# A change to a kernel

A Trainium2 kernel in raw Bass. Each change is traced through the code before it is run; then its result is given, and at the end why.

## The inputs

From the reference program:

~~~python
D_MODEL = 1024
BATCH = 1
SEQ = 256
DEPTH = 2
GRID_W = 64
CTX_LEN = 256
N_BRANCH = 4
BRANCH_WIDTH = 256
POOL_WIDTH = 256
POOL_GROUPS = 4
POOL_GROUP_DIM = POOL_WIDTH // POOL_GROUPS
POOL_WINDOWS = (2, 4, 8, 16)
NA_HEADS = 4
NA_HEAD_DIM = 64
NA_WIDTH = NA_HEADS * NA_HEAD_DIM
NA_ROWS = 8
NA_COLS = 16
DIFF_HEADS = 4
DIFF_HEAD_DIM = 32
DIFF_QK_WIDTH = DIFF_HEADS * 2 * DIFF_HEAD_DIM
DIFF_V_WIDTH = DIFF_HEADS * 2 * DIFF_HEAD_DIM
MLA_HEADS = 4
MLA_NOPE_DIM = 64
MLA_ROPE_DIM = 32
MLA_V_DIM = 64
MLA_Q_RANK = 256
MLA_KV_RANK = 128
FFN_HIDDEN = 2816
N_ADA = 9
ROPE_BASE = 10000.0
Q_BLOCK = 128
NORM_EPS = 1e-6
NEG_INF = -1e30
MIX_SPLITS = (POOL_WIDTH, NA_WIDTH, NA_WIDTH, NA_WIDTH, DIFF_QK_WIDTH, DIFF_QK_WIDTH, DIFF_V_WIDTH, MLA_Q_RANK, MLA_KV_RANK, MLA_ROPE_DIM, N_BRANCH * D_MODEL)
MIX_IN_WIDTH = sum(MIX_SPLITS)
kernel_name = 'hybrid_pool_na_diff_mla_dit_block'
~~~

The reference program's inputs, by name, type and shape:

~~~text
x: float32 [1, 256, 1024]
c: float32 [1, 1024]
ctx: float32 [1, 256, 1024]
c_ctx: float32 [1024]
ada_w: float32 [2, 1024, 9216]
ada_b: float32 [2, 9216]
norm_g: float32 [2, 3, 1024]
ffn_w_in: float32 [2, 2, 1024, 5632]
ffn_w_out: float32 [2, 2, 2816, 1024]
mix_w_in: float32 [2, 1024, 6304]
pool_w: float32 [2, 4, 64, 64]
pool_scale: float32 [2, 256]
na_rpb: float32 [2, 4, 15, 31]
diff_lambda: float32 [2, 4, 32]
diff_subln_g: float32 [2, 64]
mla_q_norm_g: float32 [2, 256]
mla_kv_norm_g: float32 [2, 128]
mla_w_qb: float32 [2, 256, 384]
mla_w_kvb: float32 [2, 128, 512]
branch_w_out: float32 [2, 4, 256, 1024]
mix_w_out: float32 [2, 1024, 1024]
final_norm_g: float32 [1024]
~~~

## The kernel

This version passes the check below. Parts that the changes do not touch are left out, as marked.

~~~python
from contextlib import ExitStack
import numpy as np
import concourse.bass as bass
from concourse import mybir
F32 = mybir.dt.float32
F32R = mybir.dt.float32r
ALU = mybir.AluOpType
ACT = mybir.ActivationFunctionType
AX_X = mybir.AxisListType.X
P = 128
D = 1024
KT = D // P
LAT = 256
CTX = 256
TOK = LAT + CTX
DEPTH = 2
# ... lines 17 to 19 left out
GRID_W = 64
NA_ROWS, NA_COLS = 8, 16
RPB_ROWS, RPB_COLS = 2 * NA_ROWS - 1, 2 * NA_COLS - 1
GRID_ROWS = LAT // GRID_W
RPB_USED = 2 * GRID_ROWS - 1
# ... lines 25 to 39 stand in the diff
    [("nq", c, 256 + c * P) for c in range(2)]
    + [("nk", c, 512 + c * P) for c in range(2)]
# ... lines 42 to 47 stand in the diff
POOL_BR, NA_BR, DIFF_BR, MLA_BR = range(4)
OUT_PARTS = ((0, 8), (8, 8), (16, 6))
ADA_GROUP = 256
ADA_GROUPS = 3 * D // ADA_GROUP
ADA_SLOTS = 2 * ADA_GROUPS
ADA_ROWS = 4
ADA0_PLACES = 7
ADA0_FIRST = 2 * D // ADA_GROUP
def mixing_stages():
    def gated(br):
        out = []
        for half in range(2):
            out += [("gate", br, 4 * half + n) for n in range(4)] + [("branch", br, half)]
        return out
    def ada(first, last):
        return [("ada", n) for n in range(first, last)]
# ... lines 64 to 70 stand in the diff
        (MLA_BR, woven([("proj", n) for n in range(len(PROJ_NA))] + gated(DIFF_BR), ada(8, 16))),
        (NA_BR, woven(gated(MLA_BR), ada(16, 24))),
# ... lines 73 to 76 left out
def slot_bases():
    base, at = {}, 0
# ... lines 79 to 96 left out
    half, quarter = ROT // 2, ROT // 4
# ... lines 98 to 100 left out
    perm = np.zeros((P, P), np.float32)
# ... lines 102 to 111 left out
    ones = np.ones((P, P), np.float32)
    j = np.arange(P) % GRID_W
    start = np.clip(j - NA_COLS // 2, 0, GRID_W - NA_COLS)[:, None]
    key = np.arange(GRID_W)[None, :]
# ... lines 116 to 131 left out
def build(nc, stack, t):
# ... lines 133 to 135 left out
    def sem(name):
        return stack.enter_context(nc.semaphore(name))
    raw = sb("w_raw", [P, RING, KT, P])
    w_hi = sb("w_hi", [P, RING, KT, P], F32R)
    w_lo = sb("w_lo", [P, RING, KT, P], F32R)
    h = sb("h", [P, KT, TOK])
    xh = sb("xh", [P, KT, TOK], F32R)
    xl = sb("xl", [P, KT, TOK], F32R)
    work = sb("work", [P, 4, TOK])
    silu, prod = work[:, 0:2, :], work[:, 2:4, :]
    bias = work[:, :, :].rearrange("p h (b i k) -> p h b i k", b=2, i=GRID_ROWS)
    ssq = sb("ssq", [P, TOK])
    sq = sb("sq", [P, 2, TOK])
    rstd = sb("rstd", [P, TOK])
    tab = sb("tab", [P, 2 * LAT + 4 * P + GRID_W + 2])
    cos, sin = tab[:, 0:LAT], tab[:, LAT:2 * LAT]
    perm, ident, blocks, ones = [tab[:, 2 * LAT + n * P:2 * LAT + (n + 1) * P] for n in range(4)]
# ... lines 153 to 157 left out
    mods = sb("mods", [P, 2, 24, 2])
# ... lines 159 to 162 left out
    def view(name, unit, n, dt=F32):
# ... lines 164 to 166 left out
    feat = {("dq", 0): 0, ("dq", 1): 1, ("dk", 0): 2, ("dk", 1): 3,
            ("nq", 0): 0, ("nq", 1): 1, ("nk", 0): 2, ("nk", 1): 3,
            ("qa", 0): 16, ("qa", 1): 17, ("kva", 0): 18, ("kr", 0): 19}
    tok_unit = {"dv": 4, "nv": 4, "mv": 14, "pool": 30}
    MQ, MK, U_PT, U_P, U_Y, U_MACC = 6, 10, 16, 20, 24, 30
    y_h = view("y_h", 26, 2, F32R)
    y_l = view("y_l", 28, 2, F32R)
    m_h = view("m_h", 0, 8, F32R)
    m_l = view("m_l", 8, 8, F32R)
    def unit(n):
        return arena[:, n, :]
    def token_major(what):
        u = tok_unit[what]
        return arena[:, u:u + 2, :].rearrange("p a (t c) -> p (a t) c", c=256)
# ... lines 181 to 184 left out
    norm_tmp = [unit(40 + n) for n in range(4)]
    pool_mat = arena[:, 32:36, :].rearrange("p g (t n) -> p g t n", t=2)
    pooled = arena[:, 36:38, :]
# ... lines 188 to 193 left out
    w_qb = silu.rearrange("p a n -> p (a n)")[:, 0:768].rearrange("p (k n) -> p k n", k=2)
    w_kvb = prod[:, 0, :]
    w_pool = prod[:, 1, 0:256].rearrange("p (g n) -> p g n", g=2)
    rpb_rows = nc.dram_tensor("rpb_rows", [DEPTH, 4, RPB_USED, GRID_W, RPB_COLS], F32).ap()
    ps = stack.enter_context(nc.psum_tensor("ps", [P, 8, TOK], F32))
    SUM_BANK, PT_BANK, O_BANK, S_BANKS = 6, 4, 5, 3
# ... lines 200 to 208 left out
    def pool_scale_col(l, p):
        return cols[:, P + 88 + 2 * l + p:P + 89 + 2 * l + p]
    def q_g_col(l, p):
        return cols[:, P + 92 + 2 * l + p:P + 93 + 2 * l + p]
    def kv_g_col(l):
        return cols[:, P + 96 + l:P + 97 + l]
# ... lines 215 to 224 left out
        return small[:, 24 + comp % 8:25 + comp % 8]
    def exp_inv(comp):
# ... lines 227 to 232 stand in the diff
    w_hi_ready, w_lo_ready = sem("w_hi_ready"), sem("w_lo_ready")
    w_used = sem("w_used")
    in_loaded, rows_loaded, tab_loaded, lam_loaded = sem("in_loaded"), sem("rows_loaded"), sem("tab_loaded"), sem("lam_loaded")
    consts_set, eps_set, ssq_reset = sem("consts_set"), sem("eps_set"), sem("ssq_reset")
    xt_ready, xt_copied = sem("xt_ready"), sem("xt_copied")
    cols_t_ready, cols_ready, cond_ready, s4_ready = sem("cols_t_ready"), sem("cols_ready"), sem("cond_ready"), sem("s4_ready")
    lam_step, lam_exp, lam_bc, lam_ready = sem("lam_step"), sem("lam_exp"), sem("lam_bc"), sem("lam_ready")
    ada0_rows_ready, ada_rows_copied = sem("ada0_rows_ready"), sem("ada_rows_copied")
# ... lines 241 to 247 stand in the diff
    proj_ready = sem("proj_ready")
    pooled_t, pooled_ready, pool_y_t, y_pool_ready = sem("pooled_t"), sem("pooled_ready"), sem("pool_y_t"), sem("y_pool_ready")
    msq_ready, msum_ready, mstd_ready, mrstd_ready, mnorm_ready = [sem(n) for n in ("msq_ready", "msum_ready", "mstd_ready", "mrstd_ready", "mnorm_ready")]
    rot_ready, rope_step = sem("rot_ready"), sem("rope_step")
    mla_t, mla_ready, kr_spread, mrot_ready = [sem(n) for n in ("mla_t", "mla_ready", "kr_spread", "mrot_ready")]
    score_ready, biased, max_step, max_ready = [sem(n) for n in ("score_ready", "biased", "max_step", "max_ready")]
    exp_ready, inv_step, probs_ready = [sem(n) for n in ("exp_ready", "inv_step", "probs_ready")]
    probs_t, probs_t_copied, attn_t, attn_ready = [sem(n) for n in ("probs_t", "probs_t_copied", "attn_t", "attn_ready")]
    dsq_ready, dsum_ready, dstd_ready, dinv_ready, dnorm_ready = [sem(n) for n in ("dsq_ready", "dsum_ready", "dstd_ready", "dinv_ready", "dnorm_ready")]
    y_h_ready, y_l_ready = sem("y_h_ready"), sem("y_l_ready")
# ... lines 258 to 265 left out
    def query_tokens(l):
        return TOK if l < DEPTH - 1 else LAT
    def halves(n):
        return [(0, slice(0, LAT)), (1, slice(LAT, TOK))][:n // LAT]
# ... lines 270 to 287 left out
    PROJ_ALL = PROJ_SLOTS + len(PROJ_NA)
    def stage_events(l, k):
        items = stages[k][1]
        slot = base[l, 1, "mix"] + sum(len(it) for _, it in stages[:k])
        us = stage_units[l][k]
        done = 0
        events = []
        for n in range(len(us) + 1):
# ... lines 296 to 298 left out
            for m in range(done, upto):
                events.append(("item", slot + m, items[m]))
            done = upto
# ... lines 302 to 308 stand in the diff
        return events
    def bank_uses(l):
        uses, tanhs, gates, projs = {}, 32 * l, 32 * l, PROJ_ALL * l + PROJ_SLOTS
# ... lines 312 to 318 stand in the diff
                elif e[0] == "item" and e[2][0] == "gate":
                    tanhs += 1
                    uses[e[2]] = (order, tanh_ready, tanhs)
# ... lines 322 to 333 left out
    uses = [bank_uses(l) for l in range(DEPTH)]
    use_at = [{v[0]: v for v in uses[l].values()} for l in range(DEPTH)]
    def stream_bank(l, key):
        return 6 + uses[l][key][0] % 2
    def bank_free(eng, l, key):
        order = uses[l][key][0]
        if order >= 2:
            _, reader, count = use_at[l][order - 2]
            eng.wait_ge(reader, count)
    def steps(eng, iters, body_slots, body, peel=False):
# ... lines 344 to 441 left out
        for tt in range(2):
# ... lines 443 to 446 left out
    def _(pool):
# ... lines 448 to 459 left out
        for half in range(2):
            pool.dma_start(rows[98:100, 1, half * 64:half * 64 + 64], t["diff_subln_g"]).then_inc(rows_loaded, 16)
        pool.dma_start(tab[:, :], t["tables"]).then_inc(tab_loaded, 16)
        pool.dma_start(lam_row[:, 0:256], t["diff_lambda"].rearrange("l q d -> (l q d)").rearrange("(a n) -> a n", a=1)).then_inc(lam_loaded, 16)
        for l in range(DEPTH):
            for hd in range(4):
                first = NA_ROWS - GRID_ROWS
                src = t["na_rpb"][l, hd, first:first + RPB_USED, :].unsqueeze(1).to_broadcast([RPB_USED, GRID_W, RPB_COLS])
# ... lines 468 to 478 stand in the diff
            pool.dma_start(w_qb, t["mla_w_qb"][l].rearrange("(k p) n -> p k n", p=P)).then_inc(mix_loaded, 16)
            pool.dma_start(w_kvb, t["mla_w_kvb"][l]).then_inc(mix_loaded, 16)
            pool.memset(w_pool, 0.0).then_inc(consts_set, 1)
            pool.wait_ge(consts_set, l + 1)
            for g in range(4):
# ... lines 484 to 490 stand in the diff
                                  offset=(l * 4 + hd) * RPB_USED * GRID_W * RPB_COLS
                                  + (GRID_ROWS - 1 - r) * GRID_W * RPB_COLS + NA_COLS - 1,
                                  ap=[[RPB_COLS - 1, GRID_W], [GRID_W * RPB_COLS, GRID_ROWS], [1, GRID_W]])
                    pool.dma_start(bias[r % 2 * 64:r % 2 * 64 + 64, hd, r // 2], src).then_inc(bias_loaded, 16)
# ... lines 495 to 509 left out
    def _(pe):
# ... lines 511 to 523 left out
        def three_passes(dst, hi, lo, mh, ml, first, last):
            pe.matmul(dst, lo, mh, start=first, stop=False)
            pe.matmul(dst, hi, ml, start=False, stop=False)
            return pe.matmul(dst, hi, mh, start=False, stop=last)
        def slot_products(b, i, body_slots, s, dst, mh, ml, kt=KT, first=True, last=True):
            at = (b + s) % RING
            pe.wait_ge(w_lo_ready, i * body_slots + (b + s + 1))
            for k in range(kt):
                mm = three_passes(dst, w_hi[:, at, k, :], w_lo[:, at, k, :], mh(k), ml(k),
                                  first and k == 0, last and k == kt - 1)
            mm.then_inc(w_used, 1)
# ... lines 535 to 548 left out
        def first_ada(first, last):
# ... lines 550 to 555 left out
            for m in range(first, last):
# ... lines 557 to 560 left out
                for k in range(KT):
                    mm = pe.matmul(ps[0:2, ADA0_BANKS[m % 2], 0:ADA_GROUP], sc[:, :, k], ada0[:, place, k, :],
                                   start=(k == 0), stop=(k == KT - 1))
                mm.then_inc(ada0_used, 1)
                if m > first:
                    columns(m - 1)
            columns(last - 1)
# ... lines 568 to 573 stand in the diff
            b = base[l, sub, "in"]
            def pair(i, p):
                for s in (2 * p, 2 * p + 1):
                    slot_products(b, i, 4, s, ps[:, s, 0:n], lambda k: xh[:, k, 0:n], lambda k: xl[:, k, 0:n])
            def body(i):
                for p in range(2):
# ... lines 580 to 592 stand in the diff
            b = base[l, sub, "out"]
            u = update_index(l, sub)
            per = out_slots(l, sub)
            def out_body(i):
# ... lines 597 to 614 left out
                if per == 6 and c == 3:
                    mm = ada_columns(3 * l + sub + 1, i, 5, 0)
                    if i == 1:
# ... lines 618 to 698 stand in the diff
                k0 = LAT if is_ctx else 0
                for j, cc in enumerate(comp_at[l, n]):
# ... lines 701 to 735 left out
            def item(slot, it):
# ... lines 737 to 740 left out
                elif it[0] == "branch":
# ... lines 742 to 744 left out
                    for c in range(4):
                        key = ("branch", br, 4 * it[2] + c)
                        bank_free(pe, l, key)
                        for k in range(2):
                            mm = three_passes(ps[:, stream_bank(l, key), 0:nt], w_hi[:, at, 4 * k + c, :], w_lo[:, at, 4 * k + c, :],
                                              y_h[:, k, 0:nt], y_l[:, k, 0:nt], k == 0, k == 1)
                        mm.then_inc(branch_t if c < 3 else w_used, 1)
# ... lines 752 to 764 stand in the diff
                        if n + 1 in mine:
                            scores(n + 1)
                        transposes(n)
                        if n % 2 == 0 and n > mine[0]:
                            values(n - 1)
                    elif e[0] == "item":
# ... lines 771 to 776 stand in the diff
                            pe.wait_ge(dsq_ready, 2 * l + p + 1)
                            pe.matmul(ps[:, stream_bank(l, ("subnorm", p)), 0:nt], blocks, sq[:, p, 0:nt],
# ... lines 779 to 782 left out
            for i in range(2):
                for s in range(4):
                    at = (b + s) % RING
# ... lines 786 to 799 left out
        for l in range(DEPTH):
            for sub in range(3):
                norm_sum(3 * l + sub, tokens(l, sub))
                if (l, sub) == (0, 0):
                    pe.wait_ge(mods_ready, 1)
                    first_ada(ADA0_FIRST, ADA_GROUPS)
                    pe.wait_ge(gates_ready, 1)
                if sub != 1:
# ... lines 808 to 816 stand in the diff
            for k in range(KT):
                pe.wait_ge(fin_ready, k + 1)
                mm = pe.transpose(ps[:, 2 * tt + k // 4, k % 4 * P:(k % 4 + 1) * P], norm_tmp_final(k)[:, tt * P:(tt + 1) * P], ident)
                if k % 4 == 3:
                    mm.then_inc(fin_t, 1)
    @block.scalar
    def _(act):
        def split(b, i, body_slots, s):
            at = (b + s + AHEAD) % RING
# ... lines 826 to 854 left out
        def first_ada(first, last):
            for m in range(first, last):
# ... lines 857 to 859 left out
                act.copy(ada0_rows[m % 2], ps[0:2, ADA0_BANKS[m % 2], 0:ADA_GROUP]).then_inc(ada_rows_copied, 1)
        first_ada(0, ADA0_FIRST)
        def copy_ada_rows(used, bank):
            act.wait_ge(w_used, used)
            act.copy(ada_rows, ps[0:ADA_ROWS, bank, 0:ADA_GROUP]).then_inc(ada_rows_copied, 1)
        def root(dst, src, width):
            return act.activation(dst, src, ACT.Sqrt, bias=eps_col, scale=1.0 / width)
# ... lines 867 to 872 stand in the diff
                return
            if q == 0:
# ... lines 875 to 882 stand in the diff
            def body(i):
                for p in range(2):
                    split(b, i, 4, 2 * p)
                    act.wait_ge(w_used, i * 4 + (b + 2 * p + 1))
# ... lines 887 to 897 left out
            per = out_slots(l, sub)
            def out_body(i):
                for c in range(4):
                    for part in range(per):
                        maybe_split(b, i, 4 * per, per * c + part)
                        if per == 6 and part % 2 == 1 and (3 * c + part // 2) % 2 == 1:
                            copy_ada_rows(i * 24 + (b + per * c + part), 0)
                    squares(u, i, 4, c, n)
            steps(act, 2, 12, out_body, peel=(l, sub) == (DEPTH - 1, 2))
# ... lines 907 to 947 stand in the diff
                width = CTX if is_ctx else TOK
                scale = {DIFF_BR: 32 ** -0.5, MLA_BR: 96 ** -0.5, NA_BR: 1.0}[br]
                for cc in comp_at[l, m]:
# ... lines 951 to 953 left out
                    act.activation(unit(U_P + cc % 4)[:, 0:width], ps[:, cc % S_BANKS, 0:width], ACT.Exp,
                                   bias=exp_bias(cc), scale=scale, accum_out=exp_sum(cc)).then_inc(exp_ready, 1)
# ... lines 956 to 966 left out
            def copy_out(m):
# ... lines 968 to 971 left out
                act.wait_ge(y_l_ready, 4 * l + branch_order.index(br))
                act.copy(y[r:r + 64, hd // 2, q0:q0 + LAT], ps[r:r + 64, O_BANK, 0:LAT]).then_inc(attn_ready, 1)
            def item(slot, it):
                split(slot, 0, 0, 0)
                if it[0] == "ada" and it[1] % 2 == 1:
# ... lines 977 to 983 stand in the diff
                    if count > 4:
                        act.wait_ge(gated, (count - 1) // 4 * 4)
                    act.activation(tanh_buf[it[2] % 4][:, 0:n], ps[:, stream_bank(l, it), 0:n], ACT.Tanh, scale=0.5).then_inc(tanh_ready, 1)
            for k in range(len(stages)):
                mine = stage_units[l][k]
                if mine:
                    exps(mine[0])
                for e in stage_events(l, k):
# ... lines 992 to 1000 left out
                    elif e[0] == "close":
                        copy_out(mine[-1])
                        if k == 0:
# ... lines 1004 to 1009 stand in the diff
                            root(sq[:, p, 0:n], ps[:, stream_bank(l, ("subnorm", p)), 0:n], 64).then_inc(dstd_ready, 1)
                    elif e[0] == "split":
# ... lines 1012 to 1015 left out
                        act.wait_ge(w_used, base[l, 1, "mix"] + sum(len(items) for _, items in stages[:k]))
# ... lines 1017 to 1037 left out
        for tt in range(2):
# ... lines 1039 to 1042 left out
    def _(dve):
# ... lines 1044 to 1098 left out
        def norm(l, sub):
            q, n = 3 * l + sub, tokens(l, sub)
            m = mods[:, q % 2]
            dve.wait_ge(mods_ready, q + 1)
            dve.wait_ge(std_ready, q + 1)
            dve.reciprocal(rstd[:, 0:n], rstd[:, 0:n]).then_inc(rstd_ready, 1)
# ... lines 1105 to 1124 stand in the diff
            tile = i * 4 + c
            dve.wait_ge(w_used, used)
            hk = h[:, bass.ds(tile, 1), :].rearrange("p a n -> p (a n)")
            for w, cols_of in halves(n):
                gate = m[:, bass.ds(tile + 16, 1), w:w + 1].rearrange("p a n -> p (a n)")
                last = dve.scalar_tensor_tensor(out=hk[:, cols_of], in0=ps[:, bank, cols_of], scalar=gate,
# ... lines 1131 to 1168 left out
        rope = [0]
        def rotate(dst, partner, rows_of):
            a, c = sq[rows_of, 0, 0:LAT], sq[rows_of, 1, 0:LAT]
            dve.tensor_tensor(a, partner, sin[rows_of, :], ALU.mult).then_inc(rope_step, 1)
            dve.tensor_tensor(c, dst, cos[rows_of, :], ALU.mult).then_inc(rope_step, 1)
            rope[0] += 2
            dve.wait_ge(rope_step, rope[0])
            rope[0] += 1
# ... lines 1177 to 1211 stand in the diff
                width = CTX if is_ctx else TOK
                for cc in comp_at[l, m]:
                    bank = ps[:, cc % S_BANKS, 0:width]
# ... lines 1215 to 1267 left out
            for k in range(len(stages)):
# ... lines 1269 to 1272 left out
                for e in stage_events(l, k):
# ... lines 1274 to 1279 left out
                    elif e[0] == "subnorm":
                        for p in range(2):
                            dve.wait_ge(dstd_ready, 2 * l + p + 1)
                            dve.reciprocal(sq[:, p, 0:n], sq[:, p, 0:n]).then_inc(dinv_ready, 1)
# ... lines 1284 to 1290 stand in the diff
                dve.wait_ge(m_h_ready, l * KT + c + 1)
                dve.tensor_tensor(m_l[:, c, 0:n], unit(U_MACC + c)[:, 0:n], m_h[:, c, 0:n], ALU.subtract).then_inc(m_l_ready, 1)
# ... lines 1293 to 1344 left out
~~~

## The check

Each version is built for the chip and then run in the instruction-level simulator with its race detector on. The run must end, and the outputs must be finite and agree with the reference within bounds. A version can fail by a data race, a semaphore race, a deadlock, NaN or inf, wrong values, a read of memory that it has not written, or a refusal by the build. The simulator fills memory that was never written with NaN and refuses most reads of bytes that still belong to an earlier tile. The race detector takes semaphore waits and drains, with what follows from them, as order. Queue order serves between TensorE's matmuls and transposes, except in the row-tile case below; on another engine it does not order a compute instruction's write after an earlier compute instruction's read, whatever the distance. It also counts as data races, when nothing orders them, two engines on one PSUM bank and 32-partition quadrant, reads included; two matmuls from different row tiles of one tiling mode into one bank and quadrant; and two Pool instructions in which different Q7 cores both read or both write the same 16 partitions, the cores being counted from each operand's start partition. A wait on an engine's compute instruction covers its earlier compute instructions. Most reads of SBUF or PSUM bytes last written under another tensor's name are refused, padding included.

## Change 1, to the kernel above

~~~diff
--- before.py
+++ after.py
@@ -25,15 +25,16 @@
 POOL_WINDOWS = (2, 4, 8, 16)
 ROT = 32
 ROPE_STEPS = 3 * (5 + 4)
+POOL_TILES = (2, 5, 7)
 LAM_INIT = [0.8 - 0.6 * float(np.exp(-0.3 * l)) for l in range(DEPTH)]
 RING = 4
 AHEAD = 3
 PROJ = (
-    [("pool", c, c * P) for c in range(2)]
-    + [("qa", c, 1792 + c * P) for c in range(2)]
+    [("qa", c, 1792 + c * P) for c in range(2)]
     + [("kva", 0, 2048), ("kr", 0, 2176)]
     + [("dq", c, 1024 + c * P) for c in range(2)]
     + [("dk", c, 1280 + c * P) for c in range(2)]
+    + [("pool", c, c * P) for c in range(2)]
     + [("dv", c, 1536 + c * P) for c in range(2)]
 )
 PROJ_NA = (
@@ -42,6 +43,7 @@
     + [("nv", c, 768 + c * P) for c in range(2)]
 )
 PROJ_SLOTS = len(PROJ)
+ROTATED = [("dq", 0), ("dq", 1), ("dk", 0), ("dk", 1), ("kr", 0)]
 GATE_COL = 2208
 TOKEN_MAJOR = ("pool", "dv", "nv")
 QUERY_ONLY = ("pool", "qa", "dq", "nq")
@@ -64,7 +66,10 @@
     def woven(a, b):
         out = []
         for n, x in enumerate(a):
-            out += [x] + b[n * len(b) // len(a):(n + 1) * len(b) // len(a)]
+            out += [x]
+            if x[0] == "proj" and PROJ_NA[x[1]][:2] == ("nv", 0):
+                continue
+            out += b[len([y for y in out if y in b]):(n + 1) * len(b) // len(a)]
         return out
     return [
         (DIFF_BR, woven(gated(POOL_BR), ada(0, 8))),
@@ -227,6 +232,18 @@
         return small[:, 32 + comp % 8:33 + comp % 8]
     def exp_inv2(comp):
         return small[:, 40 + comp % 8:41 + comp % 8]
+    def scaled_ready(eng, q, k):
+        if k in POOL_TILES:
+            eng.wait_ge(pool_scaled, q * len(POOL_TILES) + POOL_TILES.index(k) + 1)
+        else:
+            eng.wait_ge(dve_scaled, q * (KT - len(POOL_TILES)) + k - len([j for j in POOL_TILES if j < k]) + 1)
+    def scale_tile(eng, q, k, n, done):
+        if k >= 4:
+            eng.wait_ge(xl_ready, q * KT + k - 3)
+        for w, cols_of in halves(n):
+            last = eng.scalar_tensor_tensor(out=norm_tmp[k % 4][:, cols_of], in0=h[:, k, cols_of],
+                                            scalar=mods[:, q % 2, 8 + k, w:w + 1], in1=rstd[:, cols_of], op0=ALU.mult, op1=ALU.mult)
+        last.then_inc(done, 1)
     def norm_tmp_final(k):
         return unit(8 + k // 2)[:, k % 2 * LAT:(k % 2 + 1) * LAT]
     w_loaded = [sem(f"w_loaded{s}") for s in range(RING)]
@@ -241,7 +258,8 @@
     ada_cols_ready, mod_step, mods_ready, gates_ready = [sem(n) for n in ("ada_cols_ready", "mod_step", "mods_ready", "gates_ready")]
     h_ready, sq_ready, ssq_ready = sem("h_ready"), sem("sq_ready"), sem("ssq_ready")
     sums_ready, std_ready, rstd_ready = sem("sums_ready"), sem("std_ready"), sem("rstd_ready")
-    xn_ready, xm_ready, xh_ready, xl_ready = sem("xn_ready"), sem("xm_ready"), sem("xh_ready"), sem("xl_ready")
+    dve_scaled, pool_scaled = sem("dve_scaled"), sem("pool_scaled")
+    xh_ready, xl_ready = sem("xh_ready"), sem("xl_ready")
     silu_ready, prod_ready, hid_h_ready, hid_l_ready = sem("silu_ready"), sem("prod_ready"), sem("hid_h_ready"), sem("hid_l_ready")
     mix_loaded, pool_loaded, bias_loaded, bias_ready = sem("mix_loaded"), sem("pool_loaded"), sem("bias_loaded"), sem("bias_ready")
     rpb_stored = sem("rpb_stored")
@@ -302,7 +320,9 @@
         if us:
             events.append(("close",))
         first_item = next(m for m, e in enumerate(events) if e[0] == "item")
-        if k == 1:
+        if k == 0:
+            events[first_item + 1:first_item + 1] = [("pool_y",)]
+        elif k == 1:
             events[first_item + 1:first_item + 1] = [("subnorm",), ("split",)]
         elif k > 1:
             events[first_item:first_item] = [("split",)]
@@ -312,7 +332,11 @@
         order = 0
         for k in range(len(stages)):
             for e in stage_events(l, k):
-                if e[0] == "subnorm":
+                if e[0] == "pool_y":
+                    for p in range(2):
+                        uses["pool_y", p] = (order, y_pool_ready, l + 1)
+                        order += 1
+                elif e[0] == "subnorm":
                     for p in range(2):
                         uses["subnorm", p] = (order, dstd_ready, 2 * l + p + 1)
                         order += 1
@@ -468,11 +492,10 @@
                 pool.dma_start(rpb_rows[l, hd], src).then_inc(rpb_stored, 16)
         pool.wait_ge(rpb_stored, 16 * 4 * DEPTH)
         def norm(q, n):
+            pool.wait_ge(mods_ready, q + 1)
             pool.wait_ge(rstd_ready, q + 1)
-            for k in range(KT):
-                if k >= 2:
-                    pool.wait_ge(xm_ready, q * KT + k - 1)
-                pool.tensor_tensor(norm_tmp[k % 2][:, 0:n], h[:, k, 0:n], rstd[:, 0:n], ALU.mult).then_inc(xn_ready, 1)
+            for k in POOL_TILES:
+                scale_tile(nc.gpsimd, q, k, n, pool_scaled)
         for l in range(DEPTH):
             norm(3 * l, tokens(l, 0))
             norm(3 * l + 1, tokens(l, 1))
@@ -484,7 +507,7 @@
                 r = g % 2 * 64
                 pool.dma_start(w_pool[r:r + 64, g // 2, r:r + 64], t["pool_w"][l, g]).then_inc(pool_loaded, 16)
             pool.dma_start(pool_mat, t["pool_mats"]).then_inc(pool_loaded, 16)
-            pool.wait_ge(mla_t, 10 * (l + 1))
+            pool.wait_ge(pool_y_t, l + 1)
             for hd in range(4):
                 for r in range(GRID_ROWS):
                     src = bass.AP(tensor=rpb_rows.tensor,
@@ -568,6 +591,17 @@
         def norm_sum(q, n):
             pe.wait_ge(ssq_ready, KT * (q + 1))
             pe.matmul(ps[:, SUM_BANK, 0:n], ones, ssq[:, 0:n], start=True, stop=True).then_inc(sums_ready, 1)
+        def first_slots(q, b, banks, n):
+            for k in range(KT):
+                pe.wait_ge(xl_ready, q * KT + k + 1)
+                for s in range(2):
+                    if k == 0:
+                        pe.wait_ge(w_lo_ready, b + s + 1)
+                    at = (b + s) % RING
+                    mm = three_passes(ps[:, banks[s], 0:n], w_hi[:, at, k, :], w_lo[:, at, k, :],
+                                      xh[:, k, 0:n], xl[:, k, 0:n], k == 0, k == KT - 1)
+                    if k == KT - 1:
+                        mm.then_inc(w_used, 1)
         def ffn_phase(l, sub, f):
             n = tokens(l, sub)
             q = update_index(l, sub) - 1
@@ -580,13 +614,7 @@
                     if not isinstance(i, int):
                         pe.wait_ge(prod_ready, i * 2 + (f * HT + p - 1))
                     pair(i, p)
-            at = b % RING
-            pe.wait_ge(w_lo_ready, b + 1)
-            for k in range(KT):
-                pe.wait_ge(xl_ready, q * KT + k + 1)
-                mm = three_passes(ps[:, 0, 0:n], w_hi[:, at, k, :], w_lo[:, at, k, :], xh[:, k, 0:n], xl[:, k, 0:n], k == 0, k == KT - 1)
-            mm.then_inc(w_used, 1)
-            slot_products(b, 0, 4, 1, ps[:, 1, 0:n], lambda k: xh[:, k, 0:n], lambda k: xl[:, k, 0:n])
+            first_slots(q, b, (0, 1), n)
             pair(0, 1)
             with pe.Fori(1, HT // 2) as i:
                 body(i)
@@ -618,81 +646,92 @@
                         mm.then_inc(ada_cols_ready, 1)
             for i in range(2):
                 out_body(i)
-        def project(l, slot, what, bank):
+        def project(l, slot, what, banks):
             n = query_tokens(l) if what in QUERY_ONLY else TOK
-            if what in TOKEN_MAJOR:
-                at = slot % RING
-                pe.wait_ge(w_lo_ready, slot + 1)
-                for tt in range(n // P):
-                    dst, tokens_of = ps[:, bank, tt * P:(tt + 1) * P], slice(tt * P, (tt + 1) * P)
-                    for k in range(KT):
-                        mm = three_passes(dst, xh[:, k, tokens_of], xl[:, k, tokens_of],
-                                          w_hi[:, at, k, :], w_lo[:, at, k, :], k == 0, k == KT - 1)
-                mm.then_inc(w_used, 1)
-            else:
-                slot_products(slot, 0, 0, 0, ps[:, bank, 0:n], lambda k: xh[:, k, 0:n], lambda k: xl[:, k, 0:n])
+            if what not in TOKEN_MAJOR:
+                slot_products(slot, 0, 0, 0, ps[:, banks[0], 0:n], lambda k: xh[:, k, 0:n], lambda k: xl[:, k, 0:n])
+                return
+            at = (slot - 1) % RING
+            pe.wait_ge(w_lo_ready, slot + 1)
+            per = n // P // 2
+            for tt in range(n // P):
+                dst, tokens_of = ps[:, banks[tt // per], tt % per * 256:(tt % per + 1) * 256], slice(tt * P, (tt + 1) * P)
+                for k in range(KT):
+                    mm = three_passes(dst, xh[:, k, tokens_of], xl[:, k, tokens_of],
+                                      w_hi[:, at:at + 2, k, :], w_lo[:, at:at + 2, k, :], k == 0, k == KT - 1)
+            mm.then_inc(w_used, 2)
         def proj_phase(l):
             b = base[l, 1, "proj"]
-            pe.wait_ge(xl_ready, (3 * l + 2) * KT)
+            n = query_tokens(l)
+            first_slots(3 * l + 1, b, (6, 7), n)
             for s, (what, c, _) in enumerate(PROJ):
-                if s >= 8:
-                    pe.wait_ge(proj_ready, l * PROJ_ALL + s - 7)
-                project(l, b + s, what, s % 8)
-        def pool_phase(l):
-            n = query_tokens(l)
-            pe.wait_ge(proj_ready, l * PROJ_ALL + PROJ_SLOTS)
+                if s < 2 or (what in TOKEN_MAJOR and c == 0):
+                    continue
+                pe.wait_ge(proj_ready, l * PROJ_ALL + s - 1)
+                project(l, b + s, what, (6, 7) if what in TOKEN_MAJOR else (6 + s % 2,))
+                if s == 3:
+                    latent_sums(l, n)
+                elif s == 6:
+                    latent_queries(l, n)
+                elif s == 7:
+                    latent_keys_values(l)
+                elif s == 9:
+                    rotations(l)
+            pooled_sums(l, n)
+        def latent_sums(l, n):
+            pe.wait_ge(msq_ready, 3 * l + 3)
+            pe.matmul(ps[:, 0, 0:n], ones, unit(U_P)[:, 0:n], start=True, stop=False)
+            pe.matmul(ps[:, 0, 0:n], ones, unit(U_P + 1)[:, 0:n], start=False, stop=True)
+            pe.matmul(ps[:, 1, :], ones, unit(U_P + 2), start=True, stop=True).then_inc(msum_ready, 1)
+        def latent_queries(l, n):
+            pe.wait_ge(mnorm_ready, l + 1)
+            pe.wait_ge(mix_loaded, 32 * (l + 1))
+            for hd in range(4):
+                for k in range(2):
+                    mm = pe.matmul(ps[0:96, 2 + hd, 0:n], w_qb[:, k, hd * 96:(hd + 1) * 96],
+                                   unit(feat["qa", k])[:, 0:n], start=(k == 0), stop=(k == 1))
+                mm.then_inc(mla_t, 1)
+        def latent_keys_values(l):
+            for hd in range(4):
+                if hd >= 2:
+                    pe.wait_ge(mla_ready, 10 * l + hd - 1)
+                pe.matmul(ps[0:64, hd, :], w_kvb[:, hd * P:hd * P + 64], unit(feat["kva", 0]),
+                          start=True, stop=True).then_inc(mla_t, 1)
+            w_v = w_kvb.rearrange("p (h c) -> p h c", h=4)[:, :, 64:P]
+            for tt in range(4):
+                if tt % 2 == 0:
+                    pe.wait_ge(mla_ready, 10 * l + 3 + tt // 2)
+                mm = pe.matmul(ps[:, 4 + tt // 2, tt % 2 * 256:tt % 2 * 256 + 256],
+                               unit(feat["kva", 0])[:, tt * P:(tt + 1) * P], w_v, start=True, stop=True)
+                if tt % 2:
+                    mm.then_inc(mla_t, 1)
+        def rotations(l):
+            pe.wait_ge(mla_ready, 10 * (l + 1))
+            for n, key in enumerate(ROTATED):
+                mm = pe.matmul(ps[:, n // 2, n % 2 * LAT:(n % 2 + 1) * LAT], perm, unit(feat[key])[:, 0:LAT], start=True, stop=True)
+                if n % 2 or n == 4:
+                    mm.then_inc(rot_ready, 1)
+            for hd in range(4):
+                mm = pe.matmul(ps[64:96, 3 + hd // 2, hd % 2 * LAT:(hd % 2 + 1) * LAT], perm[64:96, 64:96],
+                               unit(MQ + hd)[64:96, 0:LAT], start=True, stop=True)
+                if hd % 2:
+                    mm.then_inc(mrot_ready, 1)
+        def pooled_sums(l, n):
             pe.wait_ge(pool_loaded, 16 * 5 * (l + 1))
+            pe.wait_ge(rope_step, (l + 1) * ROPE_STEPS)
             u = token_major("pool")
             for g in range(4):
                 r = g % 2 * 64
                 for half in range(n // LAT):
                     for tt in range(2):
-                        mm = pe.matmul(ps[r:r + 64, g // 2, half * LAT:(half + 1) * LAT],
+                        mm = pe.matmul(ps[r:r + 64, (5, 3)[g // 2], half * LAT:(half + 1) * LAT],
                                        u[:, 2 * half + tt, g * 64:(g + 1) * 64], pool_mat[:, g, tt, :],
                                        start=(tt == 0), stop=(tt == 1))
             mm.then_inc(pooled_t, 1)
-            pe.wait_ge(pooled_ready, l + 1)
-            for p in range(2):
-                mm = pe.matmul(ps[:, 2 + p, 0:n], w_pool[:, p, :], pooled[:, p, 0:n], start=True, stop=True)
-            mm.then_inc(pool_y_t, 1)
-        def rotate_phase(l):
-            for n, key in enumerate([("dq", 0), ("dq", 1), ("dk", 0), ("dk", 1), ("kr", 0)]):
-                if n == 0:
-                    pe.wait_ge(y_pool_ready, l + 1)
-                pe.matmul(ps[:, 2 + n, 0:LAT], perm, unit(feat[key])[:, 0:LAT], start=True, stop=True).then_inc(rot_ready, 1)
-        def mla_phase(l):
-            n = query_tokens(l)
-            pe.wait_ge(msq_ready, 3 * l + 3)
-            pe.matmul(ps[:, 0, 0:n], ones, unit(U_P)[:, 0:n], start=True, stop=False)
-            pe.matmul(ps[:, 0, 0:n], ones, unit(U_P + 1)[:, 0:n], start=False, stop=True)
-            pe.matmul(ps[:, 1, :], ones, unit(U_P + 2), start=True, stop=True).then_inc(msum_ready, 1)
-            pe.wait_ge(mnorm_ready, l + 1)
-            pe.wait_ge(mix_loaded, 32 * (l + 1))
-            pe.wait_ge(rope_step, l * ROPE_STEPS + 5 * 3)
-            for hd in range(4):
-                for k in range(2):
-                    mm = pe.matmul(ps[0:96, hd, 0:n], w_qb[:, k, hd * 96:(hd + 1) * 96],
-                                   unit(feat["qa", k])[:, 0:n], start=(k == 0), stop=(k == 1))
-                mm.then_inc(mla_t, 1)
-            for hd in range(4):
-                pe.matmul(ps[0:64, 4 + hd, :], w_kvb[:, hd * P:hd * P + 64], unit(feat["kva", 0]),
-                          start=True, stop=True).then_inc(mla_t, 1)
-            pe.wait_ge(mla_ready, 10 * l + 2)
-            w_v = w_kvb.rearrange("p (h c) -> p h c", h=4)[:, :, 64:P]
-            for tt in range(4):
-                mm = pe.matmul(ps[:, tt // 2, tt % 2 * 256:tt % 2 * 256 + 256],
-                               unit(feat["kva", 0])[:, tt * P:(tt + 1) * P], w_v, start=True, stop=True)
-                if tt % 2:
-                    mm.then_inc(mla_t, 1)
-            pe.wait_ge(mla_ready, 10 * l + 8)
-            for hd in range(4):
-                pe.matmul(ps[64:96, 4 + hd, 0:LAT], perm[64:96, 64:96], unit(MQ + hd)[64:96, 0:LAT],
-                          start=True, stop=True).then_inc(mrot_ready, 1)
         def mixing_phase(l):
             us = units[l]
-            pe.wait_ge(mla_ready, 10 * (l + 1))
-            pe.wait_ge(rope_step, (l + 1) * ROPE_STEPS)
             pe.wait_ge(kr_spread, l + 1)
+            pe.wait_ge(proj_ready, l * PROJ_ALL + PROJ_SLOTS)
             def scores(n):
                 br, hd, b, is_ctx = us[n]
                 q0 = (LAT if is_ctx else 0) + b * P
@@ -752,13 +791,20 @@
                 else:
                     bank_free(pe, l, it)
                     if it[0] == "proj":
-                        project(l, slot, PROJ_NA[it[1]][0], stream_bank(l, it))
+                        what, c, _ = PROJ_NA[it[1]]
+                        if what not in TOKEN_MAJOR:
+                            project(l, slot, what, (stream_bank(l, it),))
+                        elif c == 1:
+                            project(l, slot, what, (stream_bank(l, ("proj", it[1] - 1)), stream_bank(l, it)))
                     else:
                         slot_products(slot, 0, 0, 0, ps[:, stream_bank(l, it), 0:nt], lambda k: xh[:, k, 0:nt], lambda k: xl[:, k, 0:nt])
+            nt = query_tokens(l)
             for k in range(len(stages)):
                 mine = stage_units[l][k]
                 if mine:
                     scores(mine[0])
+                if k == 0:
+                    pe.wait_ge(pooled_ready, l + 1)
                 for e in stage_events(l, k):
                     if e[0] == "unit":
                         n = e[1]
@@ -771,6 +817,10 @@
                         item(e[1], e[2])
                     elif e[0] == "close":
                         values(mine[-1])
+                    elif e[0] == "pool_y":
+                        for p in range(2):
+                            mm = pe.matmul(ps[:, stream_bank(l, ("pool_y", p)), 0:nt], w_pool[:, p, :], pooled[:, p, 0:nt], start=True, stop=True)
+                        mm.then_inc(pool_y_t, 1)
                     elif e[0] == "subnorm":
                         for p in range(2):
                             bank_free(pe, l, ("subnorm", p))
@@ -808,9 +858,6 @@
                     ffn_phase(l, sub, 2 * l + sub // 2)
                 else:
                     proj_phase(l)
-                    pool_phase(l)
-                    rotate_phase(l)
-                    mla_phase(l)
                     mixing_phase(l)
         norm_sum(3 * DEPTH, LAT)
         for tt in range(2):
@@ -867,6 +914,7 @@
         def norm(q, n):
             if q == 0:
                 act.wait_ge(eps_set, 1)
+                act.wait_ge(mods_ready, 1)
             act.wait_ge(sums_ready, q + 1)
             root(rstd[:, 0:n], ps[:, SUM_BANK, 0:n], D).then_inc(std_ready, 1)
             if q == 3 * DEPTH:
@@ -875,8 +923,10 @@
                 for m in range(AHEAD):
                     split(-AHEAD, 0, 0, m)
             for k in range(KT):
-                act.wait_ge(xm_ready, q * KT + k + 1)
-                act.copy(xh[:, k, 0:n], norm_tmp[2 + k % 2][:, 0:n]).then_inc(xh_ready, 1)
+                scaled_ready(act, q, k)
+                for w, cols_of in halves(n):
+                    last = act.activation(xh[:, k, cols_of], norm_tmp[k % 4][:, cols_of], ACT.Identity, bias=mods[:, q % 2, k, w:w + 1])
+                last.then_inc(xh_ready, 1)
         def ffn_phase(l, sub, f):
             n = tokens(l, sub)
             b = base[l, sub, "in"]
@@ -907,41 +957,50 @@
         def mix_phase(l):
             n = query_tokens(l)
             b = base[l, 1, "proj"]
-            def projected(slot, what, c, bank):
-                act.wait_ge(w_used, slot + 1)
+            def projected(slot, what, c, banks):
                 m = n if what in QUERY_ONLY else TOK
                 if what in TOKEN_MAJOR:
-                    dst = token_major(what)[:, 0:m // P, c * P:(c + 1) * P]
-                    act.copy(dst, ps[:, bank, 0:m].rearrange("p (t n) -> p t n", n=P)).then_inc(proj_ready, 1)
-                elif what == "nq":
+                    if c == 0:
+                        return
+                    act.wait_ge(w_used, slot + 1)
+                    per = m // P // 2
+                    for j, bank in enumerate(banks):
+                        act.copy(token_major(what)[:, j * per:(j + 1) * per, :],
+                                 ps[:, bank, 0:per * 256].rearrange("p (t n) -> p t n", n=256)).then_inc(proj_ready, 1)
+                    return
+                act.wait_ge(w_used, slot + 1)
+                bank = banks[0]
+                if what in ("qa", "kva"):
+                    j = c if what == "qa" else 2
+                    act.activation(unit(U_P + j)[:, 0:m], ps[:, bank, 0:m], ACT.Square).then_inc(msq_ready, 1)
+                if what == "nq":
                     act.mul(unit(feat[what, c])[:, 0:m], ps[:, bank, 0:m], 0.125).then_inc(proj_ready, 1)
                 else:
                     act.copy(unit(feat[what, c])[:, 0:m], ps[:, bank, 0:m]).then_inc(proj_ready, 1)
+            def mla_copies(first, last):
+                for j in range(first, last):
+                    act.wait_ge(mla_t, 10 * l + j + 1)
+                    if j < 4:
+                        act.copy(unit(MQ + j)[0:96, 0:n], ps[0:96, 2 + j, 0:n]).then_inc(mla_ready, 1)
+                    elif j < 8:
+                        act.copy(unit(MK + j - 4)[0:64, :], ps[0:64, j - 4, :]).then_inc(mla_ready, 1)
+                    else:
+                        act.copy(token_major("mv")[:, 2 * (j - 8):2 * (j - 8) + 2, :],
+                                 ps[:, j - 4, :].rearrange("p (t n) -> p t n", t=2)).then_inc(mla_ready, 1)
             for s, (what, c, _) in enumerate(PROJ):
                 split(b, 0, 0, s)
-                projected(b + s, what, c, s % 8)
+                projected(b + s, what, c, (6, 7) if what in TOKEN_MAJOR else (6 + s % 2,))
+                if s == 3:
+                    act.wait_ge(msum_ready, l + 1)
+                    root(unit(U_P)[:, 0:n], ps[:, 0, 0:n], 256)
+                    root(unit(U_P + 2), ps[:, 1, :], 128).then_inc(mstd_ready, 1)
+                elif s == 6:
+                    mla_copies(0, 4)
+                elif s == 7:
+                    mla_copies(4, 10)
             act.wait_ge(pooled_t, l + 1)
-            act.copy(pooled[:, :, 0:n], ps[:, 0:2, 0:n]).then_inc(pooled_ready, 1)
-            act.wait_ge(pool_y_t, l + 1)
-            act.activation(y[:, 0, 0:n], ps[:, 2, 0:n], ACT.Copy, scale=pool_scale_col(l, 0))
-            act.activation(y[:, 1, 0:n], ps[:, 3, 0:n], ACT.Copy, scale=pool_scale_col(l, 1)).then_inc(y_pool_ready, 1)
-            act.wait_ge(y_pool_ready, l + 1)
-            act.copy(y_h[:, :, 0:n], y[:, :, 0:n]).then_inc(y_h_ready, 1)
-            for j, (key, m) in enumerate([(("qa", 0), n), (("qa", 1), n), (("kva", 0), TOK)]):
-                act.activation(unit(U_P + j)[:, 0:m], unit(feat[key])[:, 0:m], ACT.Square).then_inc(msq_ready, 1)
-            act.wait_ge(msum_ready, l + 1)
-            root(unit(U_P)[:, 0:n], ps[:, 0, 0:n], 256)
-            root(unit(U_P + 2), ps[:, 1, :], 128).then_inc(mstd_ready, 1)
-            for hd in range(4):
-                act.wait_ge(mla_t, 10 * l + hd + 1)
-                act.copy(unit(MQ + hd)[0:96, 0:n], ps[0:96, hd, 0:n]).then_inc(mla_ready, 1)
-            for hd in range(4):
-                act.wait_ge(mla_t, 10 * l + 4 + hd + 1)
-                act.copy(unit(MK + hd)[0:64, :], ps[0:64, 4 + hd, :]).then_inc(mla_ready, 1)
-            mv = token_major("mv")
-            for a in range(2):
-                act.wait_ge(mla_t, 10 * l + 8 + a + 1)
-                act.copy(mv[:, 2 * a:2 * a + 2, :], ps[:, a, :].rearrange("p (t n) -> p t n", t=2)).then_inc(mla_ready, 1)
+            act.copy(pooled[:, 0, 0:n], ps[:, 5, 0:n])
+            act.copy(pooled[:, 1, 0:n], ps[:, 3, 0:n]).then_inc(pooled_ready, 1)
             us = units[l]
             def exps(m):
                 br, _, _, is_ctx = us[m]
@@ -977,7 +1036,8 @@
                     copy_ada_rows(slot + 1, ada_bank(1))
                 elif it[0] == "proj":
                     what, c, _ = PROJ_NA[it[1]]
-                    projected(slot, what, c, stream_bank(l, it))
+                    banks = (stream_bank(l, ("proj", it[1] - 1)), stream_bank(l, it)) if what in TOKEN_MAJOR and c == 1 else (stream_bank(l, it),)
+                    projected(slot, what, c, banks)
                 elif it[0] == "gate":
                     _, _, count = uses[l][it]
                     act.wait_ge(w_used, slot + 1)
@@ -1004,6 +1064,13 @@
                             act.wait_ge(attn_ready, (unit0[l] + mine[-1] + 1) // 2)
                             for p in range(2):
                                 act.activation(sq[:, p, 0:n], y[:, p, 0:n], ACT.Square).then_inc(dsq_ready, 1)
+                    elif e[0] == "pool_y":
+                        act.wait_ge(pool_y_t, l + 1)
+                        for p in range(2):
+                            last = act.activation(y[:, p, 0:n], ps[:, stream_bank(l, ("pool_y", p)), 0:n], ACT.Copy, scale=pool_scale_col(l, p))
+                        last.then_inc(y_pool_ready, 1)
+                        act.wait_ge(y_pool_ready, l + 1)
+                        act.copy(y_h[:, :, 0:n], y[:, :, 0:n]).then_inc(y_h_ready, 1)
                     elif e[0] == "subnorm":
                         for p in range(2):
                             act.wait_ge(dsum_ready, 2 * l + p + 1)
@@ -1105,20 +1172,19 @@
             if q == 0:
                 for s in range(AHEAD):
                     split(-AHEAD, 0, 0, s)
-            def modulate(k):
-                dve.wait_ge(xn_ready, q * KT + k + 1)
-                if k >= 2:
-                    dve.wait_ge(xl_ready, q * KT + k - 1)
+            dve.wait_ge(rstd_ready, q + 1)
+            mine = [k for k in range(KT) if k not in POOL_TILES]
+            def scale_upto(last):
+                while mine and mine[0] <= last:
+                    scale_tile(dve, q, mine.pop(0), n, dve_scaled)
+            for k in range(KT):
+                scale_upto(k + 1)
+                scaled_ready(dve, q, k)
+                dve.wait_ge(xh_ready, q * KT + k + 1)
                 for w, cols_of in halves(n):
-                    last = dve.tensor_scalar(norm_tmp[2 + k % 2][:, cols_of], norm_tmp[k % 2][:, cols_of],
-                                             m[:, 8 + k, w:w + 1], m[:, k, w:w + 1], ALU.mult, ALU.add)
-                last.then_inc(xm_ready, 1)
-            modulate(0)
-            for k in range(KT):
-                if k + 1 < KT:
-                    modulate(k + 1)
-                dve.wait_ge(xh_ready, q * KT + k + 1)
-                dve.tensor_tensor(xl[:, k, 0:n], norm_tmp[2 + k % 2][:, 0:n], xh[:, k, 0:n], ALU.subtract).then_inc(xl_ready, 1)
+                    last = dve.scalar_tensor_tensor(out=xl[:, k, cols_of], in0=norm_tmp[k % 4][:, cols_of], scalar=m[:, k, w:w + 1],
+                                                    in1=xh[:, k, cols_of], op0=ALU.add, op1=ALU.subtract)
+                last.then_inc(xl_ready, 1)
         def update(l, sub, i, c, bank, n, used):
             u = update_index(l, sub)
             m = mods[:, (3 * l + sub) % 2]
@@ -1177,35 +1243,35 @@
             return dve.tensor_tensor(dst, a, c, ALU.add).then_inc(rope_step, 1)
         def mix_phase(l):
             n = query_tokens(l)
-            every = slice(0, P)
             b = base[l, 1, "proj"]
             for s in range(PROJ_SLOTS):
                 split(b, 0, 0, s)
-            for j, key in enumerate([("dq", 0), ("dq", 1), ("dk", 0), ("dk", 1), ("kr", 0)]):
-                dve.wait_ge(rot_ready, 5 * l + j + 1)
-                if j:
+                if s == 4:
+                    dve.wait_ge(mstd_ready, l + 1)
+                    dve.reciprocal(unit(U_P + 1)[:, 0:n], unit(U_P)[:, 0:n]).then_inc(mrstd_ready, 1)
+                elif s == 5:
+                    dve.reciprocal(unit(U_P + 3), unit(U_P + 2)).then_inc(mrstd_ready, 1)
+                    dve.wait_ge(mrstd_ready, 2 * (l + 1))
+                    for p in range(2):
+                        qa = unit(feat["qa", p])[:, 0:n]
+                        dve.scalar_tensor_tensor(out=qa, in0=qa, scalar=q_g_col(l, p), in1=unit(U_P + 1)[:, 0:n], op0=ALU.mult, op1=ALU.mult)
+                    kva = unit(feat["kva", 0])
+                    dve.scalar_tensor_tensor(out=kva, in0=kva, scalar=kv_g_col(l), in1=unit(U_P + 3), op0=ALU.mult, op1=ALU.mult).then_inc(mnorm_ready, 1)
+                elif s == 10:
+                    for j, key in enumerate(ROTATED):
+                        dve.wait_ge(rot_ready, 3 * l + j // 2 + 1)
+                        if j:
+                            dve.wait_ge(rope_step, rope[0])
+                        rotate(unit(feat[key])[:, 0:LAT], ps[:, j // 2, j % 2 * LAT:(j % 2 + 1) * LAT], slice(0, P))
                     dve.wait_ge(rope_step, rope[0])
-                rotate(unit(feat[key])[:, 0:LAT], ps[:, 2 + j, 0:LAT], every)
-            dve.wait_ge(y_h_ready, 4 * l + 1)
-            dve.tensor_tensor(y_l[:, :, 0:n], y[:, :, 0:n], y_h[:, :, 0:n], ALU.subtract).then_inc(y_l_ready, 1)
-            dve.wait_ge(rope_step, rope[0])
-            for hd in range(4):
-                last = dve.tensor_copy(unit(MK + hd)[64:96, :], unit(feat["kr", 0])[64:96, :])
-            last.then_inc(kr_spread, 1)
-            dve.wait_ge(mstd_ready, l + 1)
-            dve.reciprocal(unit(U_P + 1)[:, 0:n], unit(U_P)[:, 0:n])
-            dve.reciprocal(unit(U_P + 3), unit(U_P + 2)).then_inc(mrstd_ready, 1)
-            dve.wait_ge(mrstd_ready, l + 1)
-            for p in range(2):
-                qa = unit(feat["qa", p])[:, 0:n]
-                dve.scalar_tensor_tensor(out=qa, in0=qa, scalar=q_g_col(l, p), in1=unit(U_P + 1)[:, 0:n], op0=ALU.mult, op1=ALU.mult)
-            kva = unit(feat["kva", 0])
-            dve.scalar_tensor_tensor(out=kva, in0=kva, scalar=kv_g_col(l), in1=unit(U_P + 3), op0=ALU.mult, op1=ALU.mult).then_inc(mnorm_ready, 1)
-            rows_of = slice(64, 96)
-            for hd in range(4):
-                dve.wait_ge(mrot_ready, 4 * l + hd + 1)
-                dve.wait_ge(rope_step, rope[0])
-                rotate(unit(MQ + hd)[rows_of, 0:LAT], ps[rows_of, 4 + hd, 0:LAT], rows_of)
+                    for hd in range(4):
+                        last = dve.tensor_copy(unit(MK + hd)[64:96, :], unit(feat["kr", 0])[64:96, :])
+                    last.then_inc(kr_spread, 1)
+                    rows_of = slice(64, 96)
+                    for hd in range(4):
+                        dve.wait_ge(mrot_ready, 2 * l + hd // 2 + 1)
+                        dve.wait_ge(rope_step, rope[0])
+                        rotate(unit(MQ + hd)[rows_of, 0:LAT], ps[rows_of, 3 + hd // 2, hd % 2 * LAT:(hd % 2 + 1) * LAT], rows_of)
             us = units[l]
             def maxima(m):
                 br, hd, qb, is_ctx = us[m]
@@ -1284,7 +1350,7 @@
                             dve.wait_ge(dinv_ready, 2 * l + p + 1)
                             yd = y[:, p, 0:n]
                             dve.scalar_tensor_tensor(out=yd, in0=yd, scalar=subln_g[l], in1=sq[:, p, 0:n], op0=ALU.mult, op1=ALU.mult).then_inc(dnorm_ready, 1)
-                    elif e[0] == "split":
+                    elif e[0] in ("split", "pool_y"):
                         dve.wait_ge(y_h_ready, 4 * l + k + 1)
                         dve.tensor_tensor(y_l[:, :, 0:n], y[:, :, 0:n], y_h[:, :, 0:n], ALU.subtract).then_inc(y_l_ready, 1)
             for c in range(KT):
~~~

### Trace

1. The hunks, in order.
   - `POOL_TILES`, and PROJ reordered to qa0, qa1, kva, kr, dq0, dq1, dk0, dk1, pool0, pool1, dv0, dv1. `ROTATED` is added.
   - `woven` keeps nv0 and nv1 adjacent.
   - `scaled_ready` and `scale_tile` are added, with semaphores `dve_scaled` and `pool_scaled`. `xn_ready` and `xm_ready` go.
   - A `pool_y` event enters stage 0, with two uses of stream banks 6 and 7.
   - Pool scales tiles 2, 5 and 7, and waits `pool_y_t` instead of `mla_t`.
   - PE gains `first_slots`, paired token-major `project`, and the latent, rotation and pooled sums spread through `proj_phase`. `pool_y` matmuls run inside mixing.
   - ACT adds the shift when it writes xh, squares latents from PSUM, copies by pairs, and scales pool y in the event.
   - DVE gets the new scale and subtract, and the latent norm and rotations at s = 4, 5, 10. The `pool_y` event does y_l.

2. Norm, buffer reuse. Tile k writes `norm_tmp[k % 4]`, last used by tile k-4. The wait is `xl_ready, q * KT + k - 3`: tile 4 waits 1, tile 7 waits 4, each the completion of tile k-4. The xl step follows `xh_ready`, so ACT's read is covered too. DVE calls `scale_upto(k + 1)`; at k=3 tile 4 waits for xl 1, issued long before, so there is no self-block. Pool's tile 5 waits xl 2. Tile 2 at the next norm waits `rstd_ready`, which DVE posts after the previous xl steps.

3. Norm counts. DVE tiles are 0, 1, 3, 4, 6: five increments. `scaled_ready` for k=3 gives q*5 + 3 - 1 + 1 = 3, its third; k=6 gives 6 - 2 + 1 = 5. Pool's 2, 5, 7 give 1, 2, 3. ACT's bias reads mods behind `dve_scaled`, which follows DVE's `mods_ready` wait. Operands are SBUF on Pool, so its lack of PSUM access is no obstacle.

4. Projection banks. `first_slots` writes 6 and 7; bank 6 was `SUM_BANK`, but xl depends on rstd, hence on the root having read it. s=2 waits `proj_ready` 1 (qa0 out of bank 6), s=3 waits 2. s=9 waits 8, all singles out; the pair copy adds 2. s=11 waits 10. The total of 12 equals `PROJ_SLOTS`.

5. Could `w_hi[:, at:at + 2]` wrap with RING 4? It would only at at=3. A pair starts at b+8 or b+10, and nv0 at offset 6 of stage 1 (p0, p1, ada, p2, p3, ada, nv0, nv1), 18 items into the mix. An even b suffices. The lines of `slot_bases` are left out, so b's parity rests on no printed line, though FFN, projection and stage counts seen are even. For release, the split at nv1 needs slot nv0 used; PE needs only weights split three slots earlier, so no cycle follows.

6. Latents. `msq_ready` reaches 3 after kva, before PE's sums at s=3. Queries use banks 2 to 5. Keys use 0 to 3: hd=2 waits `mla_ready` 1 and hd=3 waits 2, the copies of banks 2 and 3. Values wait 3 and 4 for banks 4 and 5. Total `mla_t` is 10, matching `mla_copies(4, 10)`. Banks 0 and 1 were read by the roots before `mstd_ready`, which precedes `mnorm_ready`. DVE's in-place qa write comes after `mstd_ready`, which ACT posts after the copies.

7. Rotations wait `mla_ready` 10, then use banks 0 to 2 (increments at n=1, 3, 4) and 3 to 4. DVE waits 3l + j//2 + 1: j=4 waits the third. Nine rotations times 3 give 27, which is `ROPE_STEPS`. `pooled_sums` waits that before writing banks 5 and 3. DVE reaches s=10 needing w_used b+10, which the pool pair posts before `rotations`. That ordering holds.

8. Now `pool_y`. Stage 0 items come from `woven(gated(POOL_BR), ada(0, 8))`; the first is `("gate", POOL_BR, 0)`. With n=0 `woven` appends the gate before its ada slice, which ends at 8//10 = 0, so nothing precedes it. The event goes at `events[first_item + 1:first_item + 1]`, directly after that gate.

9. Orders in `bank_uses`: gate 0 takes order 0, `pool_y` p=0 order 1, p=1 order 2. `stream_bank` is `6 + uses[l][key][0] % 2`, giving 6, 7, 6. So p=1 overwrites the bank holding gate 0's product. The increment for a gate is in left-out lines, but `use_at` is keyed by order and stream uses take successive banks; if gate 0 did not advance it, p=0 would collide instead, on bank 6.

10. What holds p=1 back? For orders of at least 2, `bank_free` waits for the reader of order-2, here `tanh_ready` of gate 0. The `subnorm` branch calls `bank_free(pe, l, ("subnorm", p))`. The `pool_y` branch goes straight to `pe.matmul(ps[:, stream_bank(l, ("pool_y", p)), 0:nt], w_pool[:, p, :], ...)`. Its only nearby wait, `pe.wait_ge(pooled_ready, l + 1)`, stands before the event loop, so before gate 0's product exists.

11. Does another route order them? Gate 0's last matmul posts `w_used`. ACT then does `act.wait_ge(w_used, slot + 1)` and reads `ps[:, stream_bank(l, it), 0:n]`, bank 6, with `ACT.Tanh`. PE meanwhile has the p=0 matmul and then p=1 into bank 6, all partitions, with no wait. ACT's own `pool_y_t` wait comes after the Tanh and bounds nothing on PE. So the ACT read and the PE write are unordered, and the tanh could also see pool output. The Trainium skill's PSUM page says a TensorE write and another engine's access to one bank and quadrant must be kept apart by semaphores, since the hardware does not arbitrate.

12. Remaining places. p=0 in bank 7 is covered by mixing's `proj_ready` wait for all 12. The next gate, order 3, waits on order 1's `y_pool_ready`. Pool's bias DMA over `work` follows `pool_y_t`, after the last `w_pool` read. Scores in banks 0 to 2 follow `rope_step` through `pooled_sums`. y_l for pool waits `y_h_ready` 4l + 1.

13. Ranking. Everything before mixing closes on printed lines apart from the hidden slot bases. The first fault met is the unguarded bank 6 write in layer 0's `pool_y`, unordered on every schedule. Wrong values could follow, but the race detector should report the PE write against ACT's Tanh read first.

Verdict before the run: it fails with a data race (chance of passing: 5 in 100).

### Result

The version was refused by the build.

~~~text
ValueError: I-1420: Engine Pool is invalid for TensorScalarPtr instruction. Must be DVE. A scalar_tensor_tensor runs only on the Vector engine (DVE), and the compiler refuses the program. Use nc.vector.scalar_tensor_tensor
  line 470, in build: @block.gpsimd
  line 500, in _: norm(3 * l, tokens(l, 0))
  line 498, in norm: scale_tile(nc.gpsimd, q, k, n, pool_scaled)
  line 244, in scale_tile: last = eng.scalar_tensor_tensor(out=norm_tmp[k % 4][:, cols_of], in0=h[:, k, cols_of],
~~~

## Trying a fix

The error on instruction I-1420 says that Pool may not run this TensorScalarPtr instruction and that `scalar_tensor_tensor` belongs to DVE. The trace chain is `norm(3 * l, tokens(l, 0))`, then `scale_tile(nc.gpsimd, q, k, n, pool_scaled)`, then `last = eng.scalar_tensor_tensor(...)`. The change set this off by giving tiles 2, 5 and 7 to Pool through the helper shared with DVE. Before it, Pool ran only `tensor_tensor` here. A repair that keeps both products on Pool must supply them in instructions that Pool has, with a wait or an explicit drain between the dependent pair. Two `tensor_tensor` products, the second with the scale column broadcast, keep the Pool share and the one-step DVE subtract. The refusal stops the build before step 11's race can show. The `pool_y` loop lacks the `bank_free` call that `subnorm` has, so bank 6 is mended too.

~~~diff
--- before.py
+++ after.py
@@ -235,5 +235,5 @@
     def scaled_ready(eng, q, k):
         if k in POOL_TILES:
-            eng.wait_ge(pool_scaled, q * len(POOL_TILES) + POOL_TILES.index(k) + 1)
+            eng.wait_ge(pool_scaled, 2 * (q * len(POOL_TILES) + POOL_TILES.index(k) + 1))
         else:
             eng.wait_ge(dve_scaled, q * (KT - len(POOL_TILES)) + k - len([j for j in POOL_TILES if j < k]) + 1)
@@ -495,6 +495,14 @@
             pool.wait_ge(mods_ready, q + 1)
             pool.wait_ge(rstd_ready, q + 1)
-            for k in POOL_TILES:
-                scale_tile(nc.gpsimd, q, k, n, pool_scaled)
+            for j, k in enumerate(POOL_TILES):
+                if k >= 4:
+                    pool.wait_ge(xl_ready, q * KT + k - 3)
+                tmp = norm_tmp[k % 4]
+                pool.tensor_tensor(tmp[:, 0:n], h[:, k, 0:n], rstd[:, 0:n], ALU.mult).then_inc(pool_scaled, 1)
+                pool.wait_ge(pool_scaled, 2 * (q * len(POOL_TILES) + j) + 1)
+                for w, cols_of in halves(n):
+                    last = pool.tensor_tensor(tmp[:, cols_of], tmp[:, cols_of],
+                                              mods[:, q % 2, 8 + k, w:w + 1].to_broadcast([P, LAT]), ALU.mult)
+                last.then_inc(pool_scaled, 1)
         for l in range(DEPTH):
             norm(3 * l, tokens(l, 0))
@@ -820,4 +828,5 @@
                     elif e[0] == "pool_y":
                         for p in range(2):
+                            bank_free(pe, l, ("pool_y", p))
                             mm = pe.matmul(ps[:, stream_bank(l, ("pool_y", p)), 0:nt], w_pool[:, p, :], pooled[:, p, 0:nt], start=True, stop=True)
                         mm.then_inc(pool_y_t, 1)
~~~

Pool now issues only `tensor_tensor`, the form it ran before. Each tile adds two to `pool_scaled`: Pool waits for the odd count between its products, and readers wait for the even one, 6q + 2, 6q + 4 and 6q + 6. The `bank_free` call waits for gate 0's tanh, which needs nothing from `pool_y`, so no cycle arises. Risks are the SBUF broadcast operand, the parity of the left-out slot bases and further faults behind the refusal; closure looks more likely than not. Chance of passing: 77 in 100.

The patched version passed the check.

The pass confirms that Pool may run both `tensor_tensor` products, the second with a broadcast column; the patched version was not run on a chip. It cures the refusal and keeps Pool's tiles, giving up the fused multiply there. The added `bank_free` was not tested alone, so the run does not prove that it was needed, though printed lines show no other order on bank 6. They show no further place to mend.

## Why change 1 failed

The rule comes from the builder's message: a `scalar_tensor_tensor` is legal on DVE alone, wherever its operands lie. Before the change these lines were protected by the split of work. Pool's norm issued `pool.tensor_tensor`, and the product with the scale column was done by `dve.tensor_scalar`.

The missing `bank_free(pe, l, ("pool_y", p))` is a separate fault by the code: a TensorE write into a PSUM bank has to wait for the other engine's last read of that bank and quadrant. No run reached it without the wait.

On a chip. The build refuses this version, so no program exists and nothing reaches a chip.

The trace in hindsight. Step 3 went wrong. It closed the operand check with "Operands are SBUF on Pool, so its lack of PSUM access is no obstacle", testing the memory but never whether Pool may run the opcode. The call `scale_tile(nc.gpsimd, q, k, n, pool_scaled)` issues a fused instruction on Pool, where the removed Pool line used `tensor_tensor`.

Steps 8 to 11 reasoned soundly about the missing `bank_free`: orders 0, 1, 2 give banks 6, 7, 6. The patched version adds that wait and passes, which fits them but tests no version without it. Step 13 ranked this as met first, although a build refusal precedes any simulated access. Its "Everything before mixing closes on printed lines apart from the hidden slot bases" was false as well, since Pool's first `norm` call is refused. Step 5 left the pair's slot parity open; the pass fits an even base, but no printed line gives it.

To carry over. When a change hands an instruction to another engine through a helper's engine argument, check that the opcode itself is allowed there, not only the memory of its operands: `scalar_tensor_tensor` is refused on Pool. A build refusal ranks before any race.
